# A change to a kernel

A Trainium2 kernel in raw Bass for eight cores. Each change is traced through the code before it is run; then its result is given, and at the end why.

## The inputs

From the reference program:

~~~python
D_MODEL = 1024
BATCH = 8
SEQ = 2048
DEPTH = 1
DEC_BATCH = 128
DEC_SEQ = 8
PAST_LEN = 16384
PAGE_SIZE = 128
D_MIX = D_MODEL
D_REC = D_MIX // 2
D_CONV = D_MIX - D_REC
H_REC = 4
DK = D_REC // H_REC
DV = D_REC // H_REC
CONV_W = 3
D_FF = 4 * D_MODEL
CHUNK = 64
N_MOD = 6
N_IN = 4 * D_REC + 3 * D_CONV
SPLITS = (D_REC, 2 * D_REC, 3 * D_REC, 4 * D_REC,
          4 * D_REC + D_CONV, 4 * D_REC + 2 * D_CONV)
EPS = 1e-6
kernel_name = "hymba_hgrn2_shortconv_adaln_step"
def setup_inputs(seed: int = 0) -> dict:
    key = jax.random.key(seed)
    ks = jax.random.split(key, 16)
    f32 = jnp.float32
    nrm = lambda k, shp, s: jax.random.normal(k, shp, f32) * s
    return {
        "x_prompt": nrm(ks[0], (BATCH, SEQ, D_MODEL), 1.0),
        "x_sample": nrm(ks[1], (DEC_BATCH, DEC_SEQ, D_MODEL), 1.0),
        "state_rec": nrm(ks[2], (DEPTH, DEC_BATCH, H_REC, DK, DV), 1.0),
        "state_conv": nrm(ks[3], (DEPTH, DEC_BATCH, CONV_W - 1, D_CONV), 1.0),
        "c_prompt": nrm(ks[4], (BATCH, D_MODEL), 1.0),
        "c_sample": nrm(ks[5], (DEC_BATCH, D_MODEL), 1.0),
        "lower_bounds": nrm(ks[6], (DEPTH + 1, D_REC), 0.1),
        "w_ada": nrm(ks[7], (DEPTH, D_MODEL, N_MOD * D_MODEL), 0.5 * D_MODEL ** -0.5),
        "b_ada": nrm(ks[8], (DEPTH, N_MOD * D_MODEL), 0.02),
        "w_in": nrm(ks[9], (DEPTH, D_MODEL, N_IN), D_MODEL ** -0.5),
        "w_conv": nrm(ks[10], (DEPTH, CONV_W, D_CONV), CONV_W ** -0.5),
        "g_onorm": 1.0 + nrm(ks[11], (DEPTH, D_REC), 0.02),
        "w_out": nrm(ks[12], (DEPTH, D_MIX, D_MODEL), D_MIX ** -0.5),
        "w_up": nrm(ks[13], (DEPTH, D_MODEL, D_FF), D_MODEL ** -0.5),
        "w_down": nrm(ks[14], (DEPTH, D_FF, D_MODEL), D_FF ** -0.5),
        "g_final": 1.0 + nrm(ks[15], (D_MODEL,), 0.02),
    }
~~~

## The kernel

This version passes the check below. Parts that the changes do not touch are left out, as marked.

~~~python
import math
from contextlib import ExitStack
import numpy as np
import concourse.bass as bass
import concourse.mybir as mybir
from concourse.ap import AP
from concourse.bass_utils import run_bass_kernel_spmd
F32 = mybir.dt.float32
BF16 = mybir.dt.bfloat16
ALU = mybir.AluOpType
AF = mybir.ActivationFunctionType
EPS = 1e-6
NCORES = 8
MSKP, MSKS, R8, IDF, NCF = 0, 128, 256, 272, 400
ENGS = ["pe", "act", "dve", "pool", "sp"]
class Buf:
    __slots__ = ("name", "w", "r", "lo", "hi", "al")
    def __init__(self, name, lo=None, hi=None):
        self.name = name
        self.w = None
        self.r = []
        self.lo = lo
        self.hi = hi
        self.al = None
class Chan:
    __slots__ = ("sem", "count", "name", "last")
    def __init__(self, name):
        self.name = name
        self.sem = None
        self.count = 0
        self.last = None
# ... lines 32 to 38 left out
    def phys(self):
        return (self.item or self.items[0]).t
    def __getitem__(self, k):
        return Lz(self, (("i", k),))
class Lz:
    __slots__ = ("v", "chain")
    def __init__(self, v, chain):
        self.v = v
        self.chain = chain
    def __getitem__(self, k):
        return Lz(self.v, self.chain + (("i", k),))
    def rearrange(self, pat, **kw):
        return Lz(self.v, self.chain + (("r", pat, kw),))
    def bitcast(self, dt):
        return Lz(self.v, self.chain + (("b", dt),))
    def ap(self):
        x = self.v.phys()
        for c in self.chain:
            if c[0] == "i":
                x = x[c[1]]
            elif c[0] == "r":
                x = x.rearrange(c[1], **c[2])
            else:
                x = x.bitcast(c[1])
        return x
def _r(x):
    return x.ap() if isinstance(x, Lz) else x
class Prog:
    def __init__(self, nc):
        self.nc = nc
        self.all = []
        self.ops = {e: [] for e in ENGS}
        self.chans = []
        self.bufs = {}
        self.auto = {}
        self.bias = 0
        self.pools = {}
        self.nv = 0
        self.lines = {}
        self.hist = {}
    def region(self, name, lo, hi):
        assert name not in self.bufs, name
        self.bufs[name] = Buf(name, lo, hi)
    def pool(self, name, tensors):
        self.pools[name] = []
        for k, (t, lo, hi) in enumerate(tensors):
            it = Item()
            it.pool, it.k, it.t, it.lo, it.hi = name, k, t, lo, hi
            it.busy, it.free_at, it.last, it.blocks = False, 0.0, [], set()
            self.pools[name].append(it)
    def take(self, name, sub=None, line=None):
        v = Virt()
# ... lines 91 to 101 left out
    def b(self, name):
        x = self.bufs.get(name)
        if x is None:
            x = self.bufs[name] = Buf(name)
        return x
    def aliases(self, x):
        if x.al is None:
            x.al = []
            if x.lo is not None:
                x.al = [y for y in self.bufs.values() if y is not x and y.lo is not None and y.lo < x.hi and x.lo < y.hi]
        return x.al
    def chan(self, name):
        c = Chan(name)
        self.chans.append(c)
        return c
    def chan_of(self, key):
        c = self.auto.get(key)
        if c is None:
            c = self.auto[key] = self.chan("a%d" % len(self.auto))
        return c
    def op(self, eng, fn, r=(), w=(), chan=None, prio=0, begun=()):
# ... lines 123 to 125 left out
        for lst in (r, w):
            nn = []
            for x in lst:
                if isinstance(x, Virt):
                    if x not in o.virt:
                        o.virt.append(x)
                        x.ops.append(o)
                    x = x.name
                nn.append(x)
            names.append(nn)
        o.rn, o.wn = names
        rd = [self.b(x) for x in o.rn]
# ... lines 138 to 159 left out
        def add(d):
            if d is not None:
                pre[d] = True
# ... lines 163 to 180 left out
        for bb in rd:
            if bb not in wt:
                bb.r.append(o)
        for bb in rd + wt:
            if bb.lo is not None:
                self.hist.setdefault(bb.name, []).append(o)
        for d in begun:
            pre.setdefault(d, False)
        o.deps = pre
        self.all.append(o)
        return o
    def arrange(self):
        LAT = {"pe": 0.27, "act": 0.17, "dve": 0.15, "pool": 0.17, "sp": 0.05}
        ALONE = {"pool": 0.33, "sp": 0.25, "act": 0.25}
        BOTH = {"pool": 0.195, "sp": 0.09, "act": 0.09}
# ... lines 196 to 199 left out
        for o in self.all:
            for d, full in o.deps.items():
                d.kids.append((o, full))
            for v in o.virt:
                v.left += 1
        guard = {}
        for its in self.pools.values():
            for it in its:
                if it.lo is not None:
# ... lines 209 to 213 left out
                    for o in it.blocks:
                        guard.setdefault(o, []).append(it)
        free = {e: 0.0 for e in ENGS}
        queue = {"sp": [], "pool": [], "act": []}
        pend = {e: [] for e in ENGS}
        for o in self.all:
            if o.left == 0:
                pend[o.eng].append(o)
        todo = len(self.all)
        t = 0.0
# ... lines 224 to 226 left out
        def item_for(v):
            best = None
            for it in v.items:
                if not it.busy and not it.blocks and it.free_at <= t + 1e-9 and (best is None or it.free_at < best.free_at):
                    best = it
            return best
        def can(o):
            return all(v.item is not None or ((v.prev is None or v.prev.item is not None) and item_for(v) is not None) for v in o.virt)
        def let(o, full):
            for k, f in o.kids:
                if f == full:
                    lat = (LAT[o.eng] if k.eng != o.eng else (0.0 if o.eng == "pe" else 0.08)) if full else 0.0
                    k.ready = max(k.ready, t + lat)
                    k.left -= 1
                    if k.left == 0:
                        pend[k.eng].append(k)
        def done(o):
            let(o, True)
            for v in o.virt:
                v.left -= 1
                if v.left == 0:
                    v.item.busy = False
                    v.item.free_at = t + 0.2
                    v.item.last = list(v.ops)
            for it in guard.get(o, ()):
                it.blocks.discard(o)
                it.free_at = t + 0.2
        while todo or ends or landing or any(queue.values()):
            for e in ENGS:
# ... lines 256 to 275 left out
                free[e] = t + o.cost
                self.ops[e].append(o)
                todo -= 1
                let(o, False)
                if o.chan is not None:
                    queue[e].append([t + o.cost + 1.0, o.nbytes / 1e6, o])
                else:
                    ends.append((t + o.cost, o))
            nxt = []
            nxt += [x[0] for x in ends] + [x[0] for x in landing]
            for e in ENGS:
                if pend[e]:
                    nxt.append(max(free[e], min(o.ready for o in pend[e])))
                    if free[e] > t:
                        nxt.append(free[e])
                    nxt += [o.ready for o in pend[e] if o.ready > t]
            for its in self.pools.values():
# ... lines 293 to 314 left out
            for q in queue.values():
                if q and q[0][0] <= t and q[0][1] <= 1e-9:
                    x = q.pop(0)
                    landing.append((t + 1.2, x[2]))
                    if q:
                        q[0][0] = max(q[0][0], t)
# ... lines 321 to 327 left out
    def final_wait(self, eng="sp"):
        self.last_wait = [(c, c.count * 16) for c in self.chans if c.count > 0]
    def emit(self):
        nc = self.nc
        place = {}
# ... lines 333 to 336 left out
        for e in ENGS:
            for o in self.ops[e]:
                last = {}
                kept = []
                for d in [d for d, full in o.deps.items() if full] + o.held:
                    if d.chan is not None:
                        kept.append(d)
                    elif d.eng != e or e != "pe":
                        if d.eng not in last or place[last[d.eng]] < place[d]:
                            last[d.eng] = d
                for d in last.values():
                    d.signal = True
                    kept.append(d)
                waits[o] = kept
        with ExitStack() as es:
            esem = {}
            for e in ["pe", "act", "dve", "pool"]:
                esem[e] = es.enter_context(nc.semaphore("sem_" + e))
            for c in self.chans:
                c.sem = es.enter_context(nc.semaphore("ch_" + c.name))
# ... lines 357 to 367 left out
                def wait(need):
                    for k, (sem, val) in need.items():
                        if waited.get(k, 0) < val:
                            h.wait_ge(sem, val)
                            waited[k] = val
# ... lines 373 to 387 left out
            def _(t):
                run("pe", t)
            @block.scalar
            def _(t):
                run("act", t)
            @block.vector
            def _(t):
                run("dve", t)
            @block.gpsimd
            def _(t):
                run("pool", t)
            @block.sync
            def _(t):
                run("sp", t)
def _c(fn, cost, nbytes=0):
    fn.cost = cost
    fn.nbytes = nbytes
    return fn
def _n(ap):
    return _r(ap).free_size()
def f_mm(specs):
    specs = list(specs)
    cost = sum(max((_n(r_) + 6) / 2400.0, 0.056) * (4 if _r(r_).dtype == F32 else 1) for (_, _, r_, _, _) in specs)
    def fn(e):
        ins = None
        for (o_, l_, r_, st, sp_) in specs:
            ins = e.matmul(_r(o_), lhsT=_r(l_), rhs=_r(r_), start=st, stop=sp_, skip_group_check=True)
        return ins
    return _c(fn, cost)
def f_tr(specs):
    specs = list(specs)
    def fn(e):
        ins = None
        for (o_, i_, id_) in specs:
            ins = e.transpose(out=_r(o_), in_=_r(i_), identity=id_)
        return ins
    return _c(fn, 0.06 * len(specs))
def f_act(out, in_, func, scale=None, bias=None, accum=None):
    kw = {}
    cost = 0.17 + _n(in_) * 0.000833
    if scale is not None:
        kw["scale"] = scale
        if not isinstance(scale, float):
            cost += 0.10
    if bias is not None:
        kw["bias"] = bias
        if not isinstance(bias, float):
            cost += 0.10
    if accum is not None:
        kw["accum_out"] = accum
        cost += 0.19
    return _c(lambda e: e.activation(out=_r(out), in_=_r(in_), func=func, **kw), cost)
def f_tt(out, in0, in1, op, pool=False):
    n = _n(out)
    return _c(lambda e: e.tensor_tensor(out=_r(out), in0=_r(in0), in1=_r(in1), op=op), 0.06 + n * 0.00237 if pool else 0.16 + n * 0.00104)
def f_ts(out, in0, s1, s2, op0, op1=None):
    cost = 0.24 + _n(out) * 0.0006
    if op1 is None:
        return _c(lambda e: e.tensor_scalar(out=_r(out), in0=_r(in0), scalar1=s1, scalar2=None, op0=op0), cost)
    return _c(lambda e: e.tensor_scalar(out=_r(out), in0=_r(in0), scalar1=s1, scalar2=s2, op0=op0, op1=op1), cost)
def f_stt(out, in0, scalar, in1, op0, op1):
    return _c(lambda e: e.scalar_tensor_tensor(out=_r(out), in0=_r(in0), scalar=scalar, in1=_r(in1), op0=op0, op1=op1), 0.22 + _n(out) * 0.00104)
def f_scan(out, d0, d1):
    return _c(lambda e: e.tensor_tensor_scan(out=out, data0=d0, data1=d1, initial=0.0, op0=ALU.mult, op1=ALU.add), 0.16 + _n(out) * 0.00208)
def f_copy(out, in_):
    return _c(lambda e: e.tensor_copy(out=_r(out), in_=_r(in_)), 0.12 + _n(out) * 0.0006)
def f_acopy(out, in_):
    return _c(lambda e: e.activation(out=_r(out), in_=_r(in_), func=AF.Copy), 0.17 + _n(in_) * 0.000833)
def f_dma(out, in_, issue=0.1, nbytes=None):
    if nbytes is None:
        nbytes = _r(out).size() * 4
    return _c(lambda e: e.dma_start(out=_r(out), in_=_r(in_)), issue, nbytes)
def f_memset(ap, val):
    return _c(lambda e: e.memset(ap, val), 0.1 + _n(ap) * 0.0006)
def build_program(report=None):
    nc = bass.Bass("TRN2", target_bir_lowering=False)
    def din(name, shape):
        return nc.dram_tensor(name, shape, F32, kind="ExternalInput").ap()
    def dout(name, shape):
        return nc.dram_tensor(name, shape, F32, kind="ExternalOutput").ap()
    xp_d = din("xp", [2048, 1024]); xs_d = din("xs", [128, 1024])
    srec_d = din("srec", [16, 4, 128, 128]); sconv_d = din("sconv", [16, 2, 512])
    cc_d = din("cc", [17, 1024]); lbnd_d = din("lbnd", [2, 512])
    wada_d = din("w_ada", [1024, 6144]); bada_d = din("b_ada", [6144])
    win_d = din("w_in", [1024, 3584]); wconv_d = din("w_conv", [3, 512]); gon_d = din("g_onorm", [512])
    wout_d = din("w_out", [1024, 1024]); wup_d = din("w_up", [1024, 4096]); wdn_d = din("w_down", [4096, 1024])
    gfin_d = din("g_final", [1024]); cF_d = din("constF", [128, NCF]); cB_d = din("constB", [128, 256])
    yp_d = dout("yp", [2048, 1024]); ys_d = dout("ys", [128, 1024]); recp_d = dout("recp", [4, 128, 128])
    convp_d = dout("convp", [2, 512]); recs_d = dout("recs", [16, 4, 128, 128]); convs_d = dout("convs", [16, 2, 512])
    x1_d = nc.dram_tensor("x1", [2176, 1024], F32, kind="Internal").ap()
    gate_d = nc.dram_tensor("gates", [2, 17, 1024], F32, kind="Internal").ap()
    P = Prog(nc)
    A = P.op
    es = ExitStack()
    es.enter_context(nc.allow_non_contiguous_dma(reason="small one-time strided vector loads / state rows"))
    cur = [(nc.sbuf_base + 63) // 32 * 32]
    top = nc.sbuf_usable_end
    def place(name, shape, dt=F32, parts=None, region=True):
        nb_ = (4 if dt == F32 else 2) * int(np.prod(shape[1:]))
        lo = cur[0]
        t = nc.alloc_sbuf_tensor_at(name, shape, dt, offset=lo)
        cur[0] = (lo + nb_ + 31) // 32 * 32
        assert lo + nb_ <= top, (name, lo + nb_ - top)
        if not region:
            pass
        elif parts is None:
            P.region(name, lo, lo + nb_)
        else:
            for i in range(parts):
                P.region(f"{name}_{i}", lo + nb_ * i // parts, lo + nb_ * (i + 1) // parts)
        return t
    def pooled(pool, n, shape, dt=F32):
        out = []
        for i in range(n):
            out.append((place(f"{pool}{i}", shape, dt, region=False), None, None))
        return out
    W = [place(f"W{i}", [128, 8, 512], BF16) for i in range(9)]
    cB = place("cB", [128, 256], BF16)
    ident = cB[:, 0:128]; onesb = cB[:, 128:256]
    one1 = place("one1", [128, 1])
    vecT = place("vecT", [128, 72]); lbv = place("lbv", [128, 4]); oml = place("oml", [128, 4]); noml = place("noml", [128, 4])
    badaT = vecT[:, 0:48]; lbT = vecT[:, 48:56].rearrange("p (r h) -> p r h", h=4)
    wcT = vecT[:, 56:68].rearrange("p (j c) -> p j c", c=4); gon = vecT[:, 68:72]
    modT = place("modT", [128, 32, 17])
    st = place("st", [128, 64])
    h0 = place("h0", [128, 8, 512], BF16, parts=16)
    xs_ = pooled("x", 3, [128, 1024])
    P.pool("nb", pooled("nb", 2, [128, 1024], BF16))
    P.pool("tmpo", pooled("tmpo", 2, [128, 512]))
    P.pool("sb", pooled("sb", 3, [128, 512], BF16))
    shared_end = cur[0]
    h1 = place("h1", [128, 8, 512], BF16, parts=16)
    v1 = place("v1", [128, 4, 512], BF16, parts=4)
    x_lo = cur[0]
    XA = [place(f"XA{i}", [128, 8, 512], BF16) for i in range(2)]
    x_hi = cur[0]
    cur[0] = x_lo
    hS = place("hS", [128, 8, 128], BF16, parts=8)
    cur[0] = x_lo
    vm = place("vm", [128, 4, 4, 128], BF16)
    mxS = place("mxS", [128, 8, 128], BF16, parts=8)
    vS = place("vS", [128, 512], BF16)
    qS = place("qS", [128, 512], BF16)
    ktS = place("ktS", [128, 512], BF16)
    gS = place("gS", [128, 512])
    SS = [place(f"SS{i}", [128, 512]) for i in range(2)]
    fXS = place("fXS", [128, 64])
    assert cur[0] <= x_hi, cur[0] - x_hi
    cur[0] = x_hi
    SS.append(place("SS2", [128, 512]))
    def fset(i):
        return (place(f"fA{i}", [128, 512]), place(f"fB{i}", [128, 512]), place(f"fC{i}", [128, 513]),
                place(f"fX{i}", [128, 8]), place(f"fG{i}", [128, 8]))
    def uset(i):
        return (place(f"qd{i}", [128, 512], BF16), place(f"kd{i}", [128, 512], BF16), place(f"kt{i}", [128, 512], BF16),
                place(f"sm{i}", [128, 512], BF16), place(f"R{i}", [128, 512]))
    v0 = place("v0", [128, 4, 512], BF16, parts=4)
    F = [fset(i) for i in range(2)]
    U_ = [uset(i) for i in range(2)]
    CV = [(place(f"csb{i}", [128, 512]), place(f"ub{i}", [128, 640])) for i in range(2)]
    SG = [place(f"sg{i}", [128, 512]) for i in range(2)]
    Sst = place("Sst", [128, 512], parts=4)
    Tt = [place(f"T{i}", [128, 128]) for i in range(2)]
    rs0 = place("rs0", [128, 512])
    cF = place("cF", [128, NCF])
    ucarry = place("ucarry", [128, 4, 2], parts=4); ucar = place("ucar", [128, 4, 32]); uco = place("uco", [128, 4, 32])
    scT = place("scT", [128, 8, 17], BF16)
    g_lo = cur[0]
    G1 = place("G1", [128, 1024])
    m0 = place("mx0", [128, 8, 512], BF16, parts=16)
    m1_lo = cur[0]
    m1 = place("mx1", [128, 8, 512], BF16, parts=16)
    mx = [m0, m1]
    vt = [v0, v1]
    mixer_end = cur[0]
    cur[0] = g_lo
    va = place("va", [128, 256], region=False)
    vb = place("vb", [128, 512], region=False)
    cur[0] = x_lo - 12288
    F += [fset(i) for i in (2, 3)]
    U_ += [uset(i) for i in (2, 3)]
    SG.append(place("sg2", [128, 512]))
    assert cur[0] <= x_hi, cur[0] - x_hi
    cur[0] = m1_lo
    CV.append((place("csb2", [128, 512]), place("ub2", [128, 514])))
    SG.append(place("sg3", [128, 512]))
    assert cur[0] <= mixer_end
    cur[0] = shared_end
    uT = [place(f"uT{i}", [128, 512], BF16) for i in range(12)]
    W += [place(f"W{i}", [128, 8, 512], BF16) for i in (9, 10)]
    x_at = cur[0]
    xs_.append((place("x3", [128, 1024], region=False), x_at, x_at + 4096))
    uT += [place(f"uT{i}", [128, 512], BF16) for i in range(12, 32)]
    P.pool("x", xs_)
    gfin_b = place("gfin", [128, 1024])
    G2 = place("G2", [128, 1024])
    W += [place(f"W{i}", [128, 8, 512], BF16) for i in range(11, 16)]
    if report is not None:
        report["mixer"] = top - mixer_end
        report["mlp"] = top - cur[0]
    P.pool("ps", [(es.enter_context(nc.psum_tensor(f"ps{i}", [128, 512], F32)), None, None) for i in range(8)])
    rot = {}
    def turn(key, items):
        i = rot.get(key, 0)
        rot[key] = i + 1
        return items[i % len(items)]
    def bank():
        return P.take("ps")
    def wv(w_ap, c0):
        return w_ap.rearrange("(k p) n -> p k n", p=128)[:, :, c0:c0 + 512]
    wdn_v = wdn_d.rearrange("(a k p) n -> a p k n", k=8, p=128)
    def load_w(dst, dname, src, prio=0):
        A("pool", f_dma(dst, src, issue=0.9, nbytes=1 << 21), w=dname, chan="auto", prio=prio)
    mx_all = lambda i: [f"mx{i}_{q}" for q in range(16)]
    ADA = {0: (W[7], ["W7"]), 1: (W[8], ["W8"]), 2: (mx[0], mx_all(0)), 3: (mx[1], mx_all(1)), 4: (W[7], ["W7"]), 5: (W[8], ["W8"])}
    for j, b_ in enumerate((10, 11, 6, 7, 8, 9)):
        ADA[b_] = (XA[j % 2], [f"XA{j % 2}"])
    cin = U_[0][4], U_[1][4]
    for i in range(2):
        A("sp", f_dma(cin[i][0:17, :], cc_d[:, i * 512:(i + 1) * 512]), w=[f"R{i}"], chan="auto")
    A("sp", f_dma(cF[:], cF_d[:, :]), w=["cF"], chan="auto")
    for j in (0, 2, 1, 3):
        t, names = ADA[j]
        load_w(t[:, :, :], names, wv(wada_d, j * 512))
        if j == 0:
            A("pool", f_dma(cB[:], cB_d[:, :], issue=0.9), w=["cB"], chan="auto")
    vloads = ((va[0:48, 0:128], bada_d.rearrange("(c p) -> c p", p=128)),
              (va[48:56, 0:128], lbnd_d.rearrange("r (h p) -> (r h) p", p=128)),
              (va[56:64, 0:128], wconv_d.rearrange("j (c p) -> (j c) p", p=128)[0:8]),
              (va[0:4, 128:256], wconv_d.rearrange("j (c p) -> (j c) p", p=128)[8:12]),
              (va[4:8, 128:256], gon_d.rearrange("(h p) -> h p", p=128)))
    for i, (dst, src) in enumerate(vloads):
        A("sp", f_dma(dst, src), w=[f"va{i}"], chan="auto")
    A("dve", f_memset(one1[:], 1.0), w=["one1"])
    A("dve", f_memset(st[:], 0.0), w=[f"st{i}" for i in range(51)])
    A("dve", f_memset(ucarry[:], 0.0), w=[f"ucarry_{i}" for i in range(4)])
    A("dve", f_memset(Sst[:], 0.0), w=[f"Sst_{i}" for i in range(4)])
    bk = bank()
    A("pe", f_tr([(bk[:, 0:64], va[0:64, 0:128], cF[0:64, IDF:IDF + 64]), (bk[:, 64:72], va[0:8, 128:256], cF[0:8, IDF:IDF + 8])]),
      r=[f"va{i}" for i in range(5)] + ["cF", "G1"], w=[bk])
    A("dve", f_copy(vecT[:, :], bk[:, 0:72]), r=[bk], w=["vecT"])
    for i in range(2):
        t = F[i][0][0:17, :]
        A("act", f_act(t, cin[i][0:17, :], AF.Exp, scale=-1.0), r=[f"R{i}"], w=[f"fA{i}"])
        A("act", f_act(t, t, AF.Ln, bias=1.0), r=[f"fA{i}"], w=[f"fA{i}"])
        A("act", f_act(t, t, AF.Exp, scale=-1.0), r=[f"fA{i}"], w=[f"fA{i}"])
        A("dve", f_tt(U_[i][1][0:17, :], cin[i][0:17, :], t, ALU.mult), r=[f"R{i}", f"fA{i}"], w=[f"kd{i}"])
    bk = bank()
    bkb = bk[:, :].bitcast(BF16)
    A("pe", f_tr([(bkb[:, j * 32:j * 32 + 17], U_[j // 4][1][0:17, (j % 4) * 128:(j % 4 + 1) * 128], cB[0:17, 0:17]) for j in range(8)]),
      r=["kd0", "kd1", "cB"], w=[bk])
    A("act", f_acopy(scT[:], bkb[:, 0:256].rearrange("p (a b) -> p a b", b=32)[:, :, 0:17]), r=[bk], w=["scT"])
    for i in range(4):
        A("dve", f_memset(F[i][2][:, 0:1], 0.0), w=[f"fC{i}"])
    A("dve", f_tt(lbv[:], lbT[:, 1, :], lbT[:, 0, :], ALU.subtract), r=["vecT"], w=["lbv"])
    A("act", f_act(lbv[:], lbv[:], AF.Exp), r=["lbv"], w=["lbv"])
    A("act", f_act(lbv[:], lbv[:], AF.Ln, bias=1.0), r=["lbv"], w=["lbv"])
    A("act", f_act(lbv[:], lbv[:], AF.Exp, scale=-1.0), r=["lbv"], w=["lbv"])
    A("dve", f_ts(oml[:], lbv[:], -1.0, 1.0, ALU.mult, ALU.add), r=["lbv"], w=["oml"])
    A("dve", f_ts(noml[:], oml[:], -1.0, None, ALU.mult), r=["oml"], w=["noml"])
    A("dve", f_ts(gon[:], gon[:], math.sqrt(128.0), None, ALU.mult), r=["vecT"], w=["vecT"])
    def mod_cols(b_):
        t, names = ADA[b_]
        grp = {0: 0, 1: 4, 2: 8, 3: 12, 6: 16, 7: 20, 8: 24, 9: 28}[b_]
        bk = bank()
        for cj in range(4):
            A("pe", f_mm([(bk[:, cj * 17:cj * 17 + 17], t[:, k, cj * 128:(cj + 1) * 128], scT[:, k, :], k == 0, k == 7) for k in range(8)]),
              r=names + ["scT"], w=[bk])
        mname = f"mod{grp // 4}"
        A("dve", f_tt(modT[:, grp:grp + 4, :], bk[:, 0:68].rearrange("p (a b) -> p a b", b=17),
                      badaT[:, b_ * 4:b_ * 4 + 4].unsqueeze(2).to_broadcast([128, 4, 17]), ALU.add), r=[bk, "vecT"], w=[mname])
        if b_ in (2, 3, 8, 9):
            A("dve", f_ts(modT[:, grp:grp + 4, :], modT[:, grp:grp + 4, :], 1.0, None, ALU.add), r=[mname], w=[mname])
    def gate_cols(b_):
        t, names = ADA[b_]
        half = b_ % 2
        bk = bank()
        row = P.take("tmpo")
        A("sp", f_dma(row[0:17, :], bada_d[b_ * 512:(b_ + 1) * 512].partition_broadcast(17)), r=names, w=[row], chan="auto")
        A("pe", f_mm([(bk[0:17, :], scT[:, k, :], t[:, k, :], k == 0, k == 7) for k in range(8)]), r=names + ["scT"], w=[bk])
        A("dve", f_tt(row[0:17, :], bk[0:17, :], row[0:17, :], ALU.add), r=[bk, row], w=[row])
        gi = 0 if b_ < 6 else 1
        A("sp", f_dma(gate_d[gi][:, half * 512:(half + 1) * 512], row[0:17, :], nbytes=34816), r=[row], w=[f"gate{gi}{half}"], chan="out")
    def gate_rows(gi, dst, dname):
        A("sp", f_dma(dst, gate_d[gi][0].partition_broadcast(128), nbytes=524288), r=[f"gate{gi}0", f"gate{gi}1"], w=[dname], chan="auto")
    def gate_rows_s(gi, dst, dname):
        A("sp", f_dma(dst, gate_d[gi][1:17].unsqueeze(1).to_broadcast([16, 8, 1024]), nbytes=524288),
          r=[f"gate{gi}0", f"gate{gi}1"], w=[dname], chan="auto")
    def norm_rows(src, sname, dst, dname, col, pool):
        c = st[:, col:col + 1]
        cn = f"st{col}"
        A("act", f_act(dst, src, AF.Square, accum=c), r=[sname, cn], w=[dname, cn])
        A("act", f_act(c, c, AF.Ln, scale=1.0 / 1024, bias=EPS), r=[cn], w=[cn])
        A("act", f_act(c, c, AF.Exp, scale=-0.5), r=[cn], w=[cn])
        if pool:
            A("pool", f_tt(dst, src, c.to_broadcast([128, 1024]), ALU.mult, pool=True), r=[sname, cn], w=[dname])
        else:
            A("act", f_act(dst, src, AF.Copy, scale=c), r=[sname, cn], w=[dname])
    def turned(rows, h, hname, jsh, sample=False):
        n = len(rows)
        col = rows[0][1]
        def dests(jg):
            js = range(jg * 4, jg * 4 + 4)
            return [f"hS_{j}" for j in js] if hname == "hS" else [f"{hname}_{2 * j + col // 256}" for j in js]
        for jg in range(2):
            bk = bank()
            tb = bk[:, :].bitcast(BF16)
            A("pe", f_tr([(tb[:, jj * 256 + i * 128:jj * 256 + (i + 1) * 128], t[:, (jg * 4 + jj) * 128:(jg * 4 + jj + 1) * 128], ident)
                          for i, (t, _) in enumerate(rows) for jj in range(4)]), r=[t for t, _ in rows] + ["cB"], w=[bk] + dests(jg))
            mods = [f"mod{jsh // 4 + jg}", f"mod{jsh // 4 + 2 + jg}"]
            if sample:
                tmp = P.take("tmpo")
            for jj in range(4):
                j = jg * 4 + jj
                c0 = rows[0][1]
                src = tb[:, jj * 256:jj * 256 + 128 * n]
                if not sample:
                    A("dve", f_ts(h[:, j, c0:c0 + 128 * n], src, modT[:, jsh + 8 + j, 0:1], modT[:, jsh + j, 0:1], ALU.mult, ALU.add),
                      r=[bk] + mods, w=[f"{hname}_{2 * j + (c0 // 256)}"])
                else:
                    seq = lambda q: modT[:, q, 1:17].unsqueeze(2).to_broadcast([128, 16, 8])
                    v = lambda q: q.rearrange("p (s t) -> p s t", t=8)
                    dst = h[:, j, c0:c0 + 128]
                    dn = f"{hname}_{j}" if hname == "hS" else f"{hname}_{2 * j}"
                    tq = tmp[:, jj * 128:(jj + 1) * 128]
                    A("dve", f_tt(v(tq), v(src), seq(jsh + 8 + j), ALU.mult), r=[bk] + mods, w=[tmp])
                    A("dve", f_tt(v(dst), v(tq), seq(jsh + j), ALU.add), r=[tmp] + mods, w=[dn])
    def x_rows(s):
        return xs_d[:, :] if s == 16 else xp_d[s * 128:(s + 1) * 128, :]
    def normed(subs, h, hname, jsh, get, col0):
        for p0 in range(0, len(subs), 2):
            rows = []
            for s in subs[p0:p0 + 2]:
                x = get(s)
                k = P.take("nb")
                norm_rows(x[:, :], x, k[:, :], k, col0 + s, 4 <= s < 16 and col0 == 0)
                rows.append((k, subs.index(s) * 128))
            turned(rows, h, hname, jsh, sample=subs[0] == 16)
    def norm1(subs, h, hname, after=(), xs=(0, 1)):
        def get_x(s):
            x = P.take("x", xs, "norm")
            A("sp", f_dma(x[:, :], x_rows(s)), r=after, w=[x], chan="auto")
            return x
        normed(subs, h, hname, 0, get_x, 0)
    SLOT = {"f": 0, "i": 1, "q": 2, "g": 3, "C": 4, "H": 5, "B": 6}
    WCOL = {"q": 0, "f": 512, "i": 1024, "g": 1536, "B": 2048, "C": 2560, "H": 3072}
    class Tile_:
        pass
    def make_tile(kind, subs, slot, first=False):
        t = Tile_()
        t.kind = kind
        t.subs = subs
        t.first = first
        t.nh = 4 if kind == "s" else 1
        t.nt = 512 // t.nh
        t.ns = t.nt // 128
        if kind == "s":
            t.h, t.hn = hS, [f"hS_{j}" for j in range(8)]
            t.v = [(vS[:, :], "vS")]
            t.mix = lambda j: mxS[:, j, :]
            t.mixn = lambda j: [f"mxS_{j}"]
            t.rows = [lambda j: mxS[:, j, :]]
        else:
            hh, hn = ((h0, "h0"), (h1, "h1"))[slot]
            t.h = hh
            t.hn = [f"{hn}_{q}" for q in range(16)]
            t.v = [(vt[slot][:, q, :], f"v{slot}_{q}") for q in range(4)]
            t.mix = lambda j: mx[slot][:, j, :]
            t.mixn = lambda j: [f"mx{slot}_{2 * j}", f"mx{slot}_{2 * j + 1}"]
            t.rows = [lambda j, c=128 * q: mx[slot][:, j, c:c + 128] for q in range(4)]
        return t
    def proj(t, which, hs):
        bk = bank()
        w_ = W[SLOT[which]]
        for i, h in enumerate(hs):
            A("pe", f_mm([(bk[:, i * t.nt:(i + 1) * t.nt], w_[:, k, h * 128:(h + 1) * 128], t.h[:, k, :], k == 0, k == 7)
                          for k in range(8)]), r=[f"W{SLOT[which]}"] + t.hn, w=[bk])
        return bk
    def per(t, hs, f):
        for i, h in enumerate(hs):
            f(slice(i * t.nt, (i + 1) * t.nt), h)
    def values(t):
        for q in range(t.ns):
            bk = bank()
            A("pe", f_mm([(bk[:, :], t.h[:, k, 128 * q:128 * (q + 1)], W[SLOT["i"]][:, k, :], k == 0, k == 7) for k in range(8)]),
              r=[f"W{SLOT['i']}"] + t.hn, w=[bk])
            A("act", f_acopy(t.v[q][0], bk[:, :]), r=[bk], w=[t.v[q][1]])
    cs = lambda z: slice(z * 128, (z + 1) * 128)
    def unit(t, hs, si, ci, gi):
        smp = t.kind == "s"
        h = hs[0]
        (a, b, c, x, g8), (q_, k_, kt_, sm_, R_) = F[si], U_[si]
        an, bnm, cn, xn, gn = f"fA{si}", f"fB{si}", f"fC{si}", f"fX{si}", f"fG{si}"
        qn, kn, ktn, smn, Rn = f"qd{si}", f"kd{si}", f"kt{si}", f"sm{si}", f"R{si}"
        s_, sn = SG[gi], f"sg{gi}"
        if smp:
            x, xn, q_, qn, kt_, ktn, s_, sn = fXS, "fXS", qS, "qS", ktS, "ktS", gS, "gS"
# ... lines 785 to 839 left out
        SC = bank()
# ... lines 841 to 843 left out
        TR = bank()
# ... lines 845 to 849 left out
        O = bank()
        if not smp:
            U = bank()
# ... lines 853 to 866 left out
        else:
# ... lines 868 to 871 left out
            for n_, (g, z) in enumerate([(g, z) for g in range(4) for z in range(4)]):
# ... lines 873 to 875 left out
                A("sp", f_dma(S3, srec_d[4 * g:4 * g + 4, z].rearrange("s k v -> k s v")), r=["hS_0"], w=[Sn], chan="auto")
                Sb = P.take("sb")
                A("act", f_acopy(Sb[:, :], S_[:]), r=[Sn, qn], w=[Sb])
                col = lambda s: z * 128 + (4 * g + s) * 8
                A("pe", f_mm([(O[:, col(s):col(s) + 8], Sb[:, cs(s)], q_[:, col(s):col(s) + 8], False, n_ == 15) for s in range(4)]), r=[Sb, qn], w=[O])
                U = bank()
                A("pe", f_mm([(U[:, :], kt_[32 * g:32 * g + 32, cs(z)], vm[32 * g:32 * g + 32, z, :, :], True, True)]), r=[ktn, "vm", Sn], w=[U])
                A("dve", f_tt(S_[:], S_[:], U[:, :], ALU.add), r=[Sn, U], w=[Sn])
                A("pool", f_tt(S3, S3, x[:, z * 16 + 4 * g:z * 16 + 4 * g + 4].unsqueeze(2).to_broadcast([128, 4, 128]), ALU.mult, pool=True),
                  r=[Sn, xn], w=[Sn])
                A("sp", f_dma(recs_d[4 * g:4 * g + 4, z].rearrange("s k v -> k s v"), S3, nbytes=262144), r=[Sn], chan="out")
        sq = P.take("sb")
        A("act", f_act(sq[:, :], O[:, :], AF.Square), r=[O], w=[sq])
        SQ = bank()
        A("pe", f_mm([(SQ[:, :], onesb, sq[:, :], True, True)]), r=[sq, "cB"], w=[SQ])
        rs = P.take("tmpo") if smp else rs0
        rn = rs if smp else "rs0"
        A("act", f_act(rs[:, :], SQ[:, :], AF.Ln, bias=128.0 * EPS), r=[SQ], w=[rn])
        A("act", f_act(rs[:, :], rs[:, :], AF.Exp, scale=-0.5), r=[rn], w=[rn])
        A("dve", f_tt(rs[:, :], O[:, :], rs[:, :], ALU.mult), r=[O, rn], w=[rn])
        per(t, hs, lambda sl, h: A("dve", f_stt(t.mix(h), rs[:, sl], gon[:, h:h + 1], s_[:, sl], ALU.mult, ALU.mult),
                                   r=[rn, "vecT", sn], w=t.mixn(h)))
    def mixed(t, xs=(1, 2), after=2):
        names = [nm for j in range(8) for nm in t.mixn(j)]
        for q, s in enumerate(t.subs):
            x = P.take("x", xs, "mix")
            ld = A("sp", f_dma(x[:, :], x_rows(s)), r=t.mixn(after), w=[x], chan="auto")
            if t.kind == "s":
                gx = P.take("x", xs, "mix")
                gate_rows_s(0, gx[:, :], gx)
                gn = gx
            else:
                gx, gn = G1, "G1"
            for dh in range(2):
                bk = bank()
                A("pe", f_mm([(bk[:, :], t.rows[q](j), W[7 + dh][:, j, :], j == 0, j == 7) for j in range(8)]), r=[f"W{7 + dh}"] + names, w=[bk], begun=[ld])
                o = P.take("tmpo")
                half = slice(dh * 512, (dh + 1) * 512)
                A("dve", f_tt(o[:, :], bk[:, :], gx[:, half], ALU.mult), r=[bk, gn, x], w=[o])
                A("pool", f_tt(x[:, half], x[:, half], o[:, :], ALU.add, pool=True), r=[x, o], w=[x])
            A("sp", f_dma(x1_d[s * 128:(s + 1) * 128, :], x[:, :], nbytes=524288), r=[x], w=[f"x1_{s}"], chan="out")
    def conv_state(src, sname, nr, dst):
        bk = bank()
        A("pe", f_tr([(bk[0:nr, cc * 128:(cc + 1) * 128], src[:, cc, 0:nr], cF[:, IDF:IDF + 128]) for cc in range(4)]), r=sname + ["cF"], w=[bk])
        o = P.take("tmpo")
        A("act", f_acopy(o[0:nr, :], bk[0:nr, :]), r=[bk], w=[o])
        A("sp", f_dma(dst, o[0:nr, :], nbytes=nr * 2048), r=[o], chan="out")
    def load_x1(s, sub=(0,), after=()):
        x = P.take("x", sub, "norm" if sub == (0,) else "mix")
        A("sp", f_dma(x[:, :], x1_d[s * 128:(s + 1) * 128, :]), r=[f"x1_{s}"] + list(after), w=[x], chan="auto")
        return x
    def norm2(subs, h, hname, after=()):
        normed(subs, h, hname, 16, lambda s: load_x1(s, (0,), after), 17)
    WUP = [9, 10, 1, 0, 3, 4, 5, 2]
    WDN = [[6, 11, 12, 13], [14, 15, 7, 8]]
    def up(subs, h, hname):
        n = len(subs) * 128
        hn = [f"{hname}_{2 * j + q}" for j in range(8) for q in range((n + 255) // 256)]
        for fc in range(32):
            bk = bank()
            wi = WUP[fc // 4]
            A("pe", f_mm([(bk[:, 0:n], W[wi][:, k, (fc % 4) * 128:(fc % 4 + 1) * 128], h[:, k, 0:n], k == 0, k == 7) for k in range(8)]),
              r=[f"W{wi}"] + hn, w=[bk])
            rl = P.take("sb")
            A("act", f_act(rl[:, 0:n], bk[:, 0:n], AF.Relu), r=[bk], w=[rl])
            A("dve", f_tt(uT[fc][:, 0:n], rl[:, 0:n], bk[:, 0:n], ALU.mult), r=[rl, bk], w=[f"uT{fc}"])
    def down_mm(bk, q, dh, a):
        wi = WDN[dh][a]
        A("pe", f_mm([(bk[:, :], uT[a * 8 + j][:, q * 128:(q + 1) * 128], W[wi][:, j, :], a == 0 and j == 0, a == 3 and j == 7) for j in range(8)]),
          r=[f"W{wi}"] + [f"uT{a * 8 + j}" for j in range(8)], w=[bk])
    def down_out(bk, dh, x):
        o = P.take("tmpo")
        half = slice(dh * 512, (dh + 1) * 512)
        A("dve", f_tt(o[:, :], bk[:, :], G2[:, half], ALU.mult), r=[bk, "G2", x], w=[o])
        A("pool", f_tt(x[:, half], x[:, half], o[:, :], ALU.add, pool=True), r=[x, o], w=[x])
    def finish(s, x):
        col = 34 + s
        c, cn = st[:, col:col + 1], f"st{col}"
        k = P.take("nb")
        A("act", f_act(k[:, :], x[:, :], AF.Square, accum=c), r=[x, cn], w=[k, cn])
        A("act", f_act(c, c, AF.Ln, scale=1.0 / 1024, bias=EPS), r=[cn], w=[cn])
        A("act", f_act(c, c, AF.Exp, scale=-0.5), r=[cn], w=[cn])
        A("dve", f_stt(x[:, :], x[:, :], c, gfin_b[:], ALU.mult, ALU.mult), r=[x, cn, "gfin"], w=[x])
        yd = ys_d[:, :] if s == 16 else yp_d[s * 128:(s + 1) * 128, :]
        A("sp", f_dma(yd, x[:, :], nbytes=524288), r=[x], chan="out")
    def win(which):
        load_w(W[SLOT[which]][:, :, :], [f"W{SLOT[which]}"], wv(win_d, WCOL[which]))
    def ada(b_):
        t, names = ADA[b_]
        load_w(t[:, :, :], names, wv(wada_d, b_ * 512))
        if b_ in (4, 5, 10, 11):
            gate_cols(b_)
        else:
            mod_cols(b_)
    def wup(i):
        load_w(W[WUP[i]][:, :, :], [f"W{WUP[i]}"], wv(wup_d, i * 512))
    def wdn(dh, a):
        load_w(W[WDN[dh][a]][:, :, :], [f"W{WDN[dh][a]}"], wdn_v[a][:, :, dh * 512:(dh + 1) * 512])
    for b_ in (0, 2, 1, 3):
        mod_cols(b_)
    T = [make_tile("p", [4 * i, 4 * i + 1, 4 * i + 2, 4 * i + 3], i % 2, i == 0) for i in range(4)]
    TS = make_tile("s", [16], 0)
    norm1(T[0].subs, h0, "h0")
    for which in "fiqgCHB":
        win(which)
    A("sp", f_dma(vb[0:32, :], sconv_d.rearrange("s j c -> (s j) c")), w=["vb"], chan="auto")
    bk = bank()
    A("pe", f_tr([(bk[:, cc * 128:cc * 128 + 32], vb[0:32, cc * 128:(cc + 1) * 128], cF[0:32, IDF:IDF + 32]) for cc in range(4)]),
      r=["vb", "cF", "G1"], w=[bk])
    A("dve", f_copy(ucar[:], bk[:, :].rearrange("p (c t) -> p c t", t=128)[:, :, 0:32]), r=[bk], w=["ucar"])
    def mixer(t, mid=None):
        values(t)
        for i in range(4):
            if t.first:
                unit(t, [i], i, i % 3, i)
            else:
                unit(t, [i], i % 2, i % 2, i % 2)
            if mid is not None and i in mid:
                mid[i]()
    mixer(T[0], mid={3: lambda: norm1(T[1].subs, h1, "h1", ["W2"], (0, 1, 2))})
    for b_ in (4, 5):
        ada(b_)
    gate_rows(0, G1[:], "G1")
    for dh in range(2):
        load_w(W[7 + dh][:, :, :], [f"W{7 + dh}"], wv(wout_d, dh * 512))
    def sample():
        norm1([16], hS, "hS")
        values(TS)
        unit(TS, [0, 1, 2, 3], 0, 0, 0)
        conv_state(uco, ["uco"], 32, convs_d.rearrange("s j c -> (s j) c"))
    mixer(T[1], mid={0: sample, 1: lambda: norm1(T[2].subs, h0, "h0", ["W6"])})
    mixed(T[0])
    mixed(TS)
    for b_ in (10, 11, 6, 7, 8, 9):
        ada(b_)
    mixer(T[2], mid={1: lambda: norm1(T[3].subs, h1, "h1")})
    mixed(T[1])
    for i in range(2):
        wup(i)
    mixer(T[3], mid={1: lambda: norm2(T[0].subs, h0, "h0")})
    for i in range(2, 8):
        wup(i)
    conv_state(ucarry, [f"ucarry_{c}" for c in range(4)], 2, convp_d[:, :])
    A("sp", f_dma(recp_d.rearrange("h k v -> k h v"), Sst[:, :].rearrange("k (h v) -> k h v", v=128), nbytes=262144), r=[f"Sst_{h}" for h in range(4)], chan="out")
    mixed(T[2], (1, 2, 3), 0)
    mixed(T[3], (1, 2, 3), 0)
    for dh in range(2):
        for a in range(4):
            wdn(dh, a)
    gate_rows(1, G2[:], "G2")
    A("sp", f_dma(gfin_b[:], gfin_d.partition_broadcast(128)), w=["gfin"], chan="auto")
    tiles = [t.subs for t in T] + [[16]]
    for ti, subs in enumerate(tiles):
        up(subs, h0, "h0")
        if ti + 1 < len(tiles):
            norm2(tiles[ti + 1], h0, "h0", ["uT28"])
        if subs == [16]:
            gate_rows_s(1, G2[:], "G2")
        if ti == 0:
            xs = [load_x1(s, None, ["uT28"]) for s in subs]
            for dh in range(2):
                acc = [bank() for _ in subs]
                for a in range(4):
                    for q, s in enumerate(subs):
                        down_mm(acc[q], q, dh, a)
                for q, s in enumerate(subs):
                    down_out(acc[q], dh, xs[q])
            for q, s in enumerate(subs):
                finish(s, xs[q])
        else:
            for q, s in enumerate(subs):
                x = load_x1(s, (1, 2, 3), ["uT28"])
                for dh in range(2):
                    bk = bank()
                    for a in range(4):
                        down_mm(bk, q, dh, a)
                    down_out(bk, dh, x)
                finish(s, x)
    span = P.arrange()
    if report is not None:
        report["prog"] = P
        report["span"] = span
    P.final_wait("sp")
    P.emit()
    es.close()
    return nc
def _consts():
    cf = np.zeros((128, NCF), np.float32)
    p = np.arange(128)
    s_, t_ = p[:, None], p[None, :]
    cf[:, MSKP:MSKP + 128] = (t_ >= s_).astype(np.float32)
    cf[:, MSKS:MSKS + 128] = ((s_ // 8 == t_ // 8) & (t_ >= s_)).astype(np.float32)
    for c in range(4):
        cf[:, R8 + c] = (p // 8 % 4 == c)
    cf[:, IDF:IDF + 128] = np.eye(128, dtype=np.float32)
    cb = np.zeros((128, 256), np.float32)
    cb[:, 0:128] = np.eye(128, dtype=np.float32)
    cb[:, 128:256] = 1.0
    return cf, cb
_CACHE = {}
def kernel(x_prompt, x_sample, state_rec, state_conv, c_prompt, c_sample, lower_bounds, w_ada, b_ada,
           w_in, w_conv, g_onorm, w_out, w_up, w_down, g_final):
    f = lambda a: np.ascontiguousarray(np.asarray(a, dtype=np.float32))
    x_prompt, x_sample, state_rec, state_conv = f(x_prompt), f(x_sample), f(state_rec), f(state_conv)
    c_prompt, c_sample = f(c_prompt), f(c_sample)
    if "nc" not in _CACHE:
        _CACHE["nc"] = build_program()
    nc = _CACHE["nc"]
    cf, cb = _consts()
    shared = dict(lbnd=f(lower_bounds), w_ada=f(w_ada)[0], b_ada=f(b_ada)[0], w_in=f(w_in)[0], w_conv=f(w_conv)[0],
                  g_onorm=f(g_onorm)[0], w_out=f(w_out)[0], w_up=f(w_up)[0], w_down=f(w_down)[0], g_final=f(g_final),
                  constF=cf, constB=cb)
    in_maps = []
    for c in range(NCORES):
        m = dict(shared)
        m["xp"] = x_prompt[c]
        m["xs"] = np.ascontiguousarray(x_sample[16 * c:16 * (c + 1)].reshape(128, 1024))
        m["srec"] = np.ascontiguousarray(state_rec[0, 16 * c:16 * (c + 1)])
        m["sconv"] = np.ascontiguousarray(state_conv[0, 16 * c:16 * (c + 1)])
        m["cc"] = np.ascontiguousarray(np.concatenate([c_prompt[c:c + 1], c_sample[16 * c:16 * (c + 1)]], axis=0))
        in_maps.append(m)
    res = run_bass_kernel_spmd(nc, in_maps, core_ids=list(range(NCORES)))
    R = res.results
# ... lines 1099 to 1107 left out
~~~

## The check

Each version is built for the chip and then run in the instruction-level simulator with its race detector on. The run must end, and the outputs must be finite and agree with the reference within bounds. A version can fail by a data race, a semaphore race, a deadlock, NaN or inf, wrong values, a read of memory that it has not written, or a refusal by the build. The simulator fills memory that was never written with NaN and refuses most reads of bytes that still belong to an earlier tile.

## Change 1, to the kernel above

~~~diff
--- before.py
+++ after.py
@@ -501,7 +501,9 @@
         for i in range(n):
             out.append((place(f"{pool}{i}", shape, dt, region=False), None, None))
         return out
-    W = [place(f"W{i}", [128, 8, 512], BF16) for i in range(9)]
+    W = [place(f"W{i}", [128, 8, 512], BF16) for i in range(7)]
+    w7_lo = cur[0]
+    W += [place(f"W{i}", [128, 8, 512], BF16) for i in (7, 8)]
     cB = place("cB", [128, 256], BF16)
     ident = cB[:, 0:128]; onesb = cB[:, 128:256]
     one1 = place("one1", [128, 1])
@@ -563,14 +565,16 @@
     cur[0] = g_lo
     va = place("va", [128, 256], region=False)
     vb = place("vb", [128, 512], region=False)
-    cur[0] = x_lo - 12288
+    cur[0] = w7_lo
     F += [fset(i) for i in (2, 3)]
+    SG.append(place("sg2", [128, 512]))
+    assert cur[0] <= w7_lo + 16384
+    cur[0] = x_lo
     U_ += [uset(i) for i in (2, 3)]
-    SG.append(place("sg2", [128, 512]))
+    SG.append(place("sg3", [128, 512]))
     assert cur[0] <= x_hi, cur[0] - x_hi
     cur[0] = m1_lo
     CV.append((place("csb2", [128, 512]), place("ub2", [128, 514])))
-    SG.append(place("sg3", [128, 512]))
     assert cur[0] <= mixer_end
     cur[0] = shared_end
     uT = [place(f"uT{i}", [128, 512], BF16) for i in range(12)]
@@ -992,7 +996,7 @@
                 unit(t, [i], i % 2, i % 2, i % 2)
             if mid is not None and i in mid:
                 mid[i]()
-    mixer(T[0], mid={3: lambda: norm1(T[1].subs, h1, "h1", ["W2"], (0, 1, 2))})
+    mixer(T[0], mid={2: lambda: norm1(T[1].subs, h1, "h1", ["W3"], (0, 1, 2))})
     for b_ in (4, 5):
         ada(b_)
     gate_rows(0, G1[:], "G1")
~~~

### Trace

1. Hunks in order.
   - W7 and W8 are still placed after W0..W6, and `w7_lo` records their start.
   - fA/fB/fC/fX/fG 2 and 3 move from `x_lo - 12288` (h1, v1) to `w7_lo`, and sg2 is now placed right after them.
   - qd/kd/kt/sm/R 2 and 3 plus sg3 now start at `x_lo`. sg3 leaves the mx1 area.
   - norm1 for T[1] moves from after unit 3 to after unit 2, with `after` changed from W2 to W3.

2. Space. fA and fB take 2048 bytes each, fC takes 2052 padded to 2080, and fX and fG take 32 each, so one set is 6240. Two sets plus sg2 make 12480 + 2048 = 14528, below 16384. At `x_lo`, one uset is 4·1024 + 2048 = 6144. Two plus sg3 make 14336, below `x_hi - x_lo` = 16384. csb2 and ub2 take 2048 + 2080, within mx1's 8192. All three asserts hold, and no later address moves.

3. Names. `SG` still appends sg2 and then sg3 after sg0 and sg1, so `SG[gi]` and `f"sg{gi}"` agree. F and U_ keep their indices. All are placed with the default `region=True`, so `aliases` can match fC2 with W7. The bodies of `op`, `arrange` and `emit` are partly left out, so how each alias becomes a dependency cannot be fully read.

4. Who uses W7 and W8 early? ADA blocks 0 and 1: `for j in (0, 2, 1, 3)` issues `load_w` into W7 and W8 near the top. Their readers, `mod_cols(0)` and `mod_cols(1)`, are traced after norm1, turned and make_tile are defined. Is anything in F2 or F3 written between load and reader?

5. Yes: `for i in range(4): A("dve", f_memset(F[i][2][:, 0:1], 0.0), w=[f"fC{i}"])`. It is traced after the loads and before `mod_cols`.
   - fC2 starts at w7_lo + 4096. Four bytes there are W7[:, 4, 0:2].
   - fC3 starts at w7_lo + 6240 + 4096 = 10336, which is W8 byte 2144, or W8[:, 2, 48:50].
   
   Tracked order gives load, memset, matmul. Every partition then loses those weights before block 0 and block 1 are multiplied. The accesses are ordered, so this is altered data and not a race, and a bf16 reading of fp32 zero is finite.

6. Do the scans keep their zero? The next loads into W7 and W8 are `ada(4)` and `ada(5)`, traced after `mixer(T[0])`. Units 2 and 3 of T[0] therefore find fC[:, 0] = 0. T[1] to T[3] call `unit(t, [i], i % 2, ...)` and use F0 and F1 only, so wout in W7 and W8 is not overwritten.

7. How large is the damage of step 5? Blocks 0 and 1 are the first shift, so channels 0, 1, 560 and 561 each miss 128 of 1024 products. With weight deviation 0.5/32 = 0.0156 and silu(c) near 0.6 rms, the error is about 0.0156·0.6·11.3 = 0.11 in each of 4 channels. Through w_in (deviation 1/32) this gives 0.11·2/32, about 0.007 on projections near 1.1 rms, or 0.6 percent. bf16 rounding of h and weights already gives roughly 0.2 to 0.3 percent there. The mixer result is then scaled by a gate of a few tenths before joining x, so yp and ys move by a few thousandths. recp accumulates a constant v offset weighted by 1 - f: about 0.007 against a state near 0.4, or 1 to 2 percent. The bounds of the check are not printed.

8. The moved norm1. It writes h1, which no F2 or F3 buffer overlaps any more, and T[0] reads h0. Its x loads read `["W3"]`, loaded by win("g") long before. x slots 0..2 were last used by T[0]'s norms, which need nothing from unit 3. Later uT buffers over h1 are regions as before. No cycle shows.

9. The overlap of U2, U3 and sg3, at their new addresses, with hS, vm, mxS, vS, qS, ktS, gS, SS0, SS1 and XA is by region. `sample()` is traced after T[0]'s units, and XA loads come later still. The early uses of XA (ADA 10, 11, 6 to 9) are also after `mixer(T[1])`. csb2 and ub2 over mx1 follow `mod_cols(3)` as before. Nothing there writes ahead of a pending reader.

10. Weighing. No build refusal, race or deadlock shows. The one certain defect is the memset into the ada weights, which leads to F if the bounds are tight. The estimate puts it near the kernel's bf16 noise, with recp the most exposed output. The forecast leans narrowly to a pass: the riskiest access is fC2 and fC3 in W7 and W8, ordered by their regions, with an effect probably under the bound.

Verdict before the run: it passes the check (chance of passing: 52 in 100).

### Result

The version read memory that it had not written, or went out of bounds.

~~~text
RuntimeError: Attempt to read data for sbuf tensor W7_50 (id: 13) accessed memory that's potentially conflicting with
  - fC2_129 (line 488, 
~~~

## Trying a fix

Step 5 found this fault: W7_50 is read while bytes belong to fC2_129, left by the early memset; the message is cut there. fC3 does the same in W8. Both zero columns must be written after the `mod_cols` readers and before units 2 and 3.

~~~diff
--- before.py
+++ after.py
@@ -642,5 +642,5 @@
       r=["kd0", "kd1", "cB"], w=[bk])
     A("act", f_acopy(scT[:], bkb[:, 0:256].rearrange("p (a b) -> p a b", b=32)[:, :, 0:17]), r=[bk], w=["scT"])
-    for i in range(4):
+    for i in range(2):
         A("dve", f_memset(F[i][2][:, 0:1], 0.0), w=[f"fC{i}"])
     A("dve", f_tt(lbv[:], lbT[:, 1, :], lbT[:, 0, :], ALU.subtract), r=["vecT"], w=["lbv"])
@@ -978,4 +978,6 @@
     for b_ in (0, 2, 1, 3):
         mod_cols(b_)
+    for i in (2, 3):
+        A("dve", f_memset(F[i][2][:, 0:1], 0.0), w=[f"fC{i}"])
     T = [make_tile("p", [4 * i, 4 * i + 1, 4 * i + 2, 4 * i + 3], i % 2, i == 0) for i in range(4)]
     TS = make_tile("s", [16], 0)
~~~

The two memsets now follow every matmul on W7 and W8, and the overlapping regions should make them wait. Units 2 and 3 of T[0] still find their zeros, and `ada(4)` and `ada(5)` reload afterwards. No address or operation count changes. The remaining risk is a fault hidden so far in the moved norm1 or in the new overlap at `x_lo`; both look ordered, so a pass is likely. Chance of passing: 87 in 100.

The patched version passed the check.

The run confirms that moving the two memsets behind the `mod_cols` loop cures the refused read; the patched version was not run on a chip. The cure takes back no part of the change, adds no wait between other operations by the printed lines, and leaves no further early write to fset 2 or 3. The fC3 half is not proven separately, since no run tested it alone. The words "every matmul on W7 and W8" go too far: the memsets follow only the matmuls of blocks 0 and 1. The matmuls of blocks 4 and 5 and of `mixed` are traced later, each after a fresh load of these buffers. That overlapping regions make the memsets wait rests on partly left-out lines, as "should" in the forecast allows.

## Why change 1 failed

The rule is the one under "The check": most reads are refused when their bytes were last written through another buffer that overlaps the one read, whatever the value written. Order does not help, because the order itself puts the zero before the read.

Before the change, fsets 2 and 3 started at `x_lo - 12288`. Their zero columns lay in h1 and v1, where nothing was loaded and still waiting for a reader when the memsets came. By the code a chip would be harmed too: two bf16 weights per partition in each block become zero, so four shift channels are wrong. The size of the output error was not measured.

The trace in hindsight. Step 5 found the cause, with the right bytes and order. Steps 7 and 10 spoiled the forecast. They asked whether the damage stays "probably under the bound", a question about wrong values, and never tested the access against the check's refusal of such reads. Step 5 closed with "altered data and not a race" and did not consider that refusal. Step 7's error sizes are unverified estimates, against bounds that are not printed.

Step 10 also calls the access to W7 and W8 "ordered by their regions", which does not make it safe. Step 4's sequence and step 6's finding that the scans keep their zero hold; the patched version passes with the zeros written later, still before units 2 and 3. Step 2's sums are right: 12480 + 2048 = 14528 and 12288 + 2048 = 14336. The pass also bears out the conclusions of steps 8 and 9 for the moved norm1 and the new overlap at `x_lo`, as far as the check reaches. One detail of step 8 is wrong: T[0]'s norm1 takes only x slots 0 and 1, by the default `xs=(0, 1)`, so slot 2 has no earlier user. This does no harm.

To carry over. When a scratch buffer is moved over another buffer, list every write to it, early one-time memsets included, and check that none touches bytes of the other buffer between their load and their last read. In this simulator most such reads are refused whatever the numerical effect.
